# A change to a kernel

A Trainium2 kernel in raw Bass. Each change is traced through the code before it is run; then its result is given, and at the end why.

## The inputs

From the reference program:

~~~python
D_MODEL = 1024
BATCH = 1
SEQ = 256
DEPTH = 2
GRID_W = 64
NA_HEADS = 8
NA_HEAD_DIM = 64
NA_WIDTH = NA_HEADS * NA_HEAD_DIM
NA_ROWS = 8
NA_COLS = 16
Q_BLOCK_COLS = 16
KEY_BAND_COLS = Q_BLOCK_COLS + NA_COLS
N_COL_BLOCKS = GRID_W // Q_BLOCK_COLS
F_GROUPS = 4
F_GROUP_DIM = 128
F_WIDTH = F_GROUPS * F_GROUP_DIM
IN_COLS = 3 * NA_WIDTH + F_WIDTH + 2 * D_MODEL
D_FF = 2816
RMS_EPS = 1e-6
D_MIX = D_MODEL
N_MIXERS = 4
D_GROUP = D_MIX // N_MIXERS
MLA_HEADS = 4
MLA_Q_RANK = D_MODEL // 4
MLA_KV_RANK = D_MODEL // 8
MLA_NOPE = 64
MLA_ROPE = 32
MLA_V = D_GROUP // MLA_HEADS
ROPE_THETA = 10000.0
CONV_WIDTH = 3
CONV_CH = D_GROUP
POOL_WINDOWS = (2, 4, 8, 16)
POOL_GROUPS = len(POOL_WINDOWS)
POOL_CH = D_GROUP // POOL_GROUPS
SWA_HEADS = 4
SWA_KV_HEADS = 2
SWA_HEAD_DIM = D_GROUP // SWA_HEADS
SWA_WINDOW = 128
BLOCK = 128
D_FF_2 = -(-8 * D_MODEL // (3 * 256)) * 256
D_IN = sum(IN_SPLITS)
_drawn_inputs = setup_inputs
def setup_inputs(seed=0):
    out = dict(first_inputs(seed))
    for name, value in second_inputs(seed + 1).items():
        if name != "x":
            out[name + "_2"] = value
    return out
def setup_inputs(seed=0):
    import zlib
    import numpy as np
    out = dict(_drawn_inputs(seed))
    spreads = {}
    factors = {}
    for name, (base, spread) in spreads.items():
        noise = np.random.default_rng([zlib.crc32(name.encode()), seed]).standard_normal(out[name].shape)
        drawn = base * np.exp(spread * noise) if base else spread * noise
        out[name] = __import__('jax').numpy.asarray(drawn.astype(out[name].dtype))
    for name, factor in factors.items():
        out[name] = (out[name] * factor).astype(out[name].dtype)
    return out
~~~

## The kernel

This version passes the check below. Parts that the changes do not touch are left out, as marked.

~~~python
from contextlib import ExitStack
import numpy as np
import concourse.bass as bass
from concourse import mybir
F32 = mybir.dt.float32
F32R = mybir.dt.float32r
ACT = mybir.ActivationFunctionType
ALU = mybir.AluOpType
AX = mybir.AxisListType
P = 128
D = 1024
T = 256
TT = T // P
# ... lines 14 to 19 stand in the diff
BANK = 512
UNIT = 4 * BANK
SLOTS = 3
GRID_W, NA_H, NA_D, NA_COLS = 64, 8, 64, 16
GRID_H = T // GRID_W
RPB_R, RPB_C = 15, 31
NA_SCALE = NA_D ** -0.5
NA_DR = 2 * GRID_H - 1
# ... lines 28 to 95 left out
    return out
class Signals:
# ... lines 98 to 105 stand in the diff
        self.gain_m_landed = sem("gain_m_landed")
        self.gain_f_landed = sem("gain_f_landed")
# ... lines 108 to 116 left out
        self.x_written0 = sem("x_written0")
# ... lines 118 to 126 left out
        self.ffn_t0_done = sem("ffn_t0_done")
# ... lines 128 to 133 left out
        self.mixa_t0_done = sem("mixa_t0_done")
# ... lines 135 to 160 left out
        self.mixb_t0_done = sem("mixb_t0_done")
# ... lines 162 to 195 left out
        self.mla_scores = sem("mla_scores")
# ... lines 197 to 219 left out
def build(nc, a, out):
    with ExitStack() as ctx:
# ... lines 222 to 224 left out
            return ctx.enter_context(nc.psum_tensor(name, [P, BANK], F32))
        s = Signals(lambda name: ctx.enter_context(nc.semaphore(name)))
# ... lines 227 to 233 stand in the diff
        x = sb("x", [P, TT, D])
        xn = sb("xn", [P, TT, D])
# ... lines 236 to 239 left out
        gain_a = sb("gain_a", [P, D])
        gain_m = sb("gain_m", [P, D])
        gain_f = sb("gain_f", [P, D])
# ... lines 243 to 262 left out
        squared = area(12288, D)
        gate = area(0, TT, 2 * D)
        q_nat, k_nat = area(4096, TT, BANK), area(5120, TT, BANK)
# ... lines 266 to 270 left out
        oTh, oTl, fTh, fTl = bTh[:, 0:4, :], bTl[:, 0:4, :], bTh[:, 4:8, :], bTl[:, 4:8, :]
# ... lines 272 to 300 left out
        pg = [[psum(f"pg{i}{t}") for t in range(TT)] for i in range(2)]
        acc = [psum(f"acc{i}") for i in range(4)]
# ... lines 303 to 328 left out
        def _(sp):
            def dram(t, offset, *dims):
                return bass.AP(tensor=a[t].tensor, offset=offset, ap=[list(d) for d in dims])
            def load(slot, rnd, pieces):
                sp.wait_ge(s.w_lo_ready, unit(slot, rnd) + 1)
                assert len(pieces) == 2
                for dst, src in pieces:
                    sp.dma_start(dst, src).then_inc(raw_landed[slot], 16)
            def rows(name, offset, pitch, slot, at, k, n):
                dst = raw[:, slot, at:at + k * n].rearrange("p (k n) -> p k n", k=k)
                return dst, dram(name, offset, (pitch, P), (pitch * P, k), (1, n))
            def broadcast(dst, name, offset, n, sem):
                sp.dma_start(dst, dram(name, offset, (0, P), (1, n))).then_inc(sem, 16)
            def block_units(name, l, pitch, width, col, n, first, rnd):
                for half in range(2):
                    i = first + half
                    at = l * (D * pitch) + half * (4 * P * pitch) + col
                    load(i % SLOTS, rnd + i // SLOTS,
                         [rows(name, at + 2 * u * P * pitch, pitch, i % SLOTS, 2 * u * n, 2, n) for u in range(2)])
            def ffn(w_in, w_out, l, rnd, breaks=((0, None),)):
                def gate_up(slots, rnds, j):
                    for half in range(2):
                        at = l * (D * 2 * F) + half * (4 * P * 2 * F) + j * FB
                        dst = raw[:, slots[half], :].rearrange("p (k n) -> p k n", k=4)
                        load(slots[half], rnds[half],
                             [(dst[:, :, u * FB:(u + 1) * FB], dram(w_in, at + u * F, (2 * F, P), (2 * F * P, 4), (1, FB)))
                              for u in range(2)])
                def down(slot, r, j):
                    at = l * (F * D) + j * (FB * D)
                    load(slot, r, [rows(w_out, at + k * P * D, D, slot, k * D, 1, D) for k in range(2)])
                gate_up((0, 1), (rnd, rnd), 0)
                for (begin, other), (end, _) in zip(breaks, (*breaks[1:], (STEPS - 1, None))):
                    if other:
                        other()
                    with sp.Fori(begin, end) as j:
# ... lines 364 to 366 left out
            with sp.Fori(0, DEPTH) as l:
                (r1, _, _, _), (r2, _, _, _) = ffn_stages_a(l)
                sp.wait_ge(s.xn_ready1, 8 * l + 1)
                def gain():
                    broadcast(gain_a[:, :], "ffn1_norm", l * D, D, s.gain_a_landed)
                def gains():
                    broadcast(gain_m[:, :], "mix_norm", l * D, D, s.gain_m_landed)
                    broadcast(gain_f[:, :], "ffn2_norm", l * D, D, s.gain_f_landed)
                    sp.dma_start(consts_a[:, :], a["consts_a"]).then_inc(s.consts_a_landed, 16)
                def gate_biases():
                    for t in range(TT):
                        broadcast(gate[:, t, :], "mix_gate_bias", l * 2 * D, 2 * D, s.gate_bias_landed)
                def attention_bias():
                    sp.wait_ge(s.rpb_spread, 16 * DEPTH * NA_DR)
                    for t in range(TT):
                        for r in range(2):
                            first = GRID_H - 1 - (2 * t + r)
                            src = bass.AP(tensor=spread.tensor,
                                          offset=l * (GRID_W * NA_H * NA_DR * GRID_W) + first * GRID_W,
                                          ap=[[NA_H * NA_DR * GRID_W, GRID_W], [NA_DR * GRID_W, NA_H], [1, T]])
                            sp.dma_start(bias[GRID_W * r:GRID_W * (r + 1), t, :, :], src).then_inc(s.bias_landed, 16)
                ffn("ffn1_w_in", "ffn1_w_out", l, r1, ((0, gain), (2, gains), (4, gate_biases), (6, attention_bias)))
# ... lines 389 to 391 left out
                for i, name in ((16, "f_w_out"), (17, "f_w_out"), (18, "na_w_out"), (19, "na_w_out")):
                    n = i % 2
                    load(i % SLOTS, rm + i // SLOTS,
                         [rows(name, l * (BANK * D) + 2 * u * P * D + n * BANK, D, i % SLOTS, 2 * u * BANK, 2, BANK)
                          for u in range(2)])
                for n in range(2):
                    block_units("mix_w_o", l, D, 0, n * BANK, BANK, 20 + 2 * n, rm)
                ffn("ffn2_w_in", "ffn2_w_out", l, r2)
            sp.wait_ge(s.xn_ready1, 8 * DEPTH - 1)
            broadcast(gain_m[:, :], "final_norm", 0, D, s.gain_m_landed)
            sp.dma_start(consts_b[:, 0:CB_COLS], a["consts_b"]).then_inc(s.consts_b_landed, 16)
            with sp.Fori(0, DEPTH) as l:
                rm, _, _ = mixb_stage(l)
                sp.wait_ge(s.xn_ready1, 8 * DEPTH + 6 * l + 1)
                broadcast(gain_a[:, :], "attn_norm_2", l * D, D, s.gain_a_landed)
                block_units("w_in_2", l, B_IN, 0, 0, C_COLS, 0, rm)
                broadcast(gain_f[:, :], "ffn_norm_2", l * D, D, s.gain_f_landed)
# ... lines 409 to 417 left out
                block_units("w_in_2", l, B_IN, 0, 928, BANK, 6, rm)
# ... lines 419 to 425 stand in the diff
                    slot, at = (11 + i) % SLOTS, (2 * l + 1 - i // 2) * (4 * P * D) + (i % 2) * BANK
                    load(slot, rm + (11 + i) // SLOTS,
                         [rows("w_o_2", at + 2 * u * P * D, D, slot, 2 * u * BANK, 2, BANK) for u in range(2)])
                rf, _, _, _ = ffn_stage_b(l)
                ffn("w_gate_up_2", "w_down_2", l, rf)
            sp.wait_ge(s.xn_ready1, 8 * DEPTH + 6 * DEPTH - 1)
            broadcast(gain_m[:, :], "final_norm_2", 0, D, s.gain_m_landed)
            last_round = B_START + DEPTH * B_ROUNDS - 1
            for slot in range(2):
                sp.wait_ge(s.w_lo_ready, unit(slot, last_round) + 4)
                sp.sem_inc(raw_landed[slot], 32)
            for t in range(TT):
                sp.wait_ge(s.final_done, t + 1)
                sp.dma_start(out[0, tok(t), :], xn[:, t, :]).then_inc(s.out_stored, 16)
            sp.wait_ge(s.out_stored, 16 * TT)
        @block.gpsimd
        def _(pool):
# ... lines 443 to 449 left out
            def rsqrt(mean, sums, result, n, ready, ms_sem, out_sem, count):
                pool.wait_ge(ready, count)
                pool.tensor_tensor(sums, mean, eps[:, 0:n], ALU.add).then_inc(ms_sem, 1)
                pool.wait_ge(ms_sem, count)
# ... lines 454 to 496 left out
        def _(act_e):
            def spread_table():
                rpb = a["na_rpb"].tensor
                with nc.allow_non_contiguous_dma(reason="rows of 64 keys"):
                    for l in range(DEPTH):
                        for dr in range(NA_DR):
                            row = (l * NA_H * RPB_R + (dr + 8 - GRID_H)) * RPB_C + RPB_C // 2
                            src = bass.AP(tensor=rpb, offset=row, ap=[[RPB_R * RPB_C, NA_H], [-1, GRID_W], [1, GRID_W]])
                            act_e.dma_start(spread[l, :, :, dr * GRID_W:(dr + 1) * GRID_W].rearrange("q h k -> h q k"), src).then_inc(s.rpb_spread, 16)
            def refill(slot, rnd):
                u = unit(slot, rnd)
                act_e.wait_ge(s.unit_done, u + 1)
# ... lines 509 to 515 stand in the diff
                                 accum_out=ss[:, t:t + 1]).then_inc(s.sq_ready, 1)
            def transposed_hi(t, o):
# ... lines 518 to 520 left out
                                     ACT.Copy).then_inc(s.xT_hi_ready, 1)
            def begin(rnd, n, o):
# ... lines 523 to 531 stand in the diff
                def silu(t, par):
                    act_e.activation(sg[:, t, :], pg[par][t][:, 0:FB], ACT.Silu, scale=rstd[:, t:t + 1]).then_inc(s.silu_ready, 1)
                act_e.wait_ge(s.ffn_t0_done, STEPS * f + 1)
                silu(0, 0)
                refill(0, rnd + 1)
                act_e.wait_ge(s.unit_done, unit(1, rnd) + 4)
                silu(1, 0)
                def product_hi(j, par):
                    act_e.wait_ge(s.actT_tr, STEPS * f + j + 1)
                    act_e.activation(bTh[:, 2 * par:2 * par + 2, :], pg[par][0][:, :].rearrange("p (c n) -> p c n", c=2),
                                     ACT.Copy).then_inc(s.actT_hi, 1)
                with act_e.Fori(0, (STEPS - 1) // 2) as jj:
                    for par in range(2):
                        j = 2 * jj + par
                        product_hi(j, par)
                        refill(1, rnd + j + 1)
                        act_e.wait_ge(s.ffn_t0_done, STEPS * f + j + 2)
                        silu(0, 1 - par)
                        refill(2, rnd + j + 1)
                        act_e.wait_ge(s.unit_done, unit(0, rnd + j + 1) + 4)
                        silu(1, 1 - par)
                        refill(0, rnd + j + 2)
# ... lines 554 to 556 left out
            def mixer_a(l):
                rnd, r, o = mixa_stage(l)
                begin(rnd, r, o)
                def refills(*units):
                    for i in units:
                        refill(i % SLOTS, rnd + i // SLOTS)
                def block_done(b, t):
                    if t == 0:
                        act_e.wait_ge(s.mixa_t0_done, 14 * l + b + 1)
                    else:
                        act_e.wait_ge(s.unit_done, unit(0, rnd) + 2 * b + 1 + 4)
                for b, (dst, sem) in enumerate(((q_nat, s.qk_sb), (k_nat, s.qk_sb), (v_nat, s.v_sb))):
# ... lines 569 to 578 left out
                def sigmoid(g, t):
                    act_e.wait_ge(s.gate_added, 8 * l + 2 * g + t + 1)
# ... lines 581 to 587 stand in the diff
                    if 1 <= i <= 8:
                        probs_T(i - 1)
# ... lines 590 to 606 left out
                    if i == 8:
                        for g in range(3):
                            for t in range(TT):
# ... lines 610 to 616 stand in the diff
                refills(20, 21)
                transposed_hi(0, o + 1)
                transposed_hi(1, o + 1)
                refills(22, 23, 24)
            def mixer_b(l):
                rnd, r, o = mixb_stage(l)
                begin(rnd, r, o)
                def refills(*units):
                    for i in units:
                        refill(i % SLOTS, rnd + i // SLOTS)
                def done(b, i, t):
                    if t == 0:
                        act_e.wait_ge(s.mixb_t0_done, 8 * l + b + 1)
# ... lines 630 to 641 left out
                    copy(sw_nat[:, t, :], pg[1][t][:, :], s.sw_sb, rstd[:, t:t + 1])
                sw_copy(0)
# ... lines 644 to 652 stand in the diff
                    act_e.activation(mk[:, t, :].rearrange("p (h c) -> p h c", h=MLA_H)[:, :, 0:NOPE], heads[:, :, 0:NOPE], ACT.Copy)
                    copy(mv[:, t, :].rearrange("p (h c) -> p h c", h=MLA_H), heads[:, :, NOPE:], s.knope_sb)
# ... lines 655 to 689 left out
                def group_square(n, g, t, ready, count):
                    act_e.wait_ge(ready, count)
# ... lines 692 to 697 left out
                def pair_hi(k, t):
                    half = 1 - k
                    act_e.wait_ge(s.tr_done, 4 * (o + 1) + 2 * k + t + 1)
                    act_e.activation(xTh[:, 4 * half:4 * half + 4, tok(t)], pair_bank(t)[:, :].rearrange("p (c n) -> p c n", c=4),
# ... lines 702 to 729 left out
                refills(12)
                mla_exp(2)
# ... lines 732 to 740 stand in the diff
                refills(14)
                pair_hi(1, 0)
# ... lines 743 to 749 stand in the diff
            with act_e.Fori(0, DEPTH) as l:
                for m, (rnd, f, n, o) in enumerate(ffn_stages_a(l)):
# ... lines 752 to 762 left out
        @block.vector
        def _(v):
# ... lines 765 to 775 stand in the diff
                    v.wait_ge(s.xT_hi_ready, 4 * o + 2 * t + b + 1)
                    part = slice(4 * b, 4 * b + 4)
                    v.tensor_tensor(xTl[:, part, tok(t)], pg[b][t][:, :].rearrange("p (c n) -> p c n", c=4),
                                    f32(xTh[:, part, tok(t)]), ALU.subtract).then_inc(s.xT_lo_ready, 1)
            def residual(t, n, bank, factor):
                part = x[:, t, n * BANK:(n + 1) * BANK]
                v.scalar_tensor_tensor(part, bank[:, :], factor, part, ALU.mult, ALU.add).then_inc(x_written[t], 1)
            def begin(rnd, n, o, gain):
                if gain:
                    operand(n, 0, *gain)
# ... lines 786 to 793 stand in the diff
                def product(t, par, j):
                    v.wait_ge(s.silu_ready, 2 * STEPS * f + 2 * j + t + 1)
                    v.scalar_tensor_tensor(act[:, t, :], pg[par][t][:, FB:2 * FB], rstd[:, t:t + 1], sg[:, t, :],
                                           ALU.mult, ALU.mult).then_inc(s.act_ready, 1)
                product(0, 0, 0)
                refill(0, rnd + 1)
                product(1, 0, 0)
                def product_lo(j, par):
                    v.wait_ge(s.actT_hi, STEPS * f + j + 1)
                    part = slice(2 * par, 2 * par + 2)
                    v.tensor_tensor(bTl[:, part, :], pg[par][0][:, :].rearrange("p (c n) -> p c n", c=2),
                                    f32(bTh[:, part, :]), ALU.subtract).then_inc(s.actT_lo, 1)
                with v.Fori(0, (STEPS - 1) // 2) as jj:
                    for par in range(2):
                        j = 2 * jj + par
                        product_lo(j, par)
                        refill(1, rnd + j + 1)
                        product(0, 1 - par, j + 1)
                        refill(2, rnd + j + 1)
                        product(1, 1 - par, j + 1)
                        refill(0, rnd + j + 2)
                product_lo(STEPS - 1, 0)
                def add(t, n2):
                    if t == 1 and n2 == 1:
                        v.wait_ge(s.unit_done, unit(2, rnd + STEPS - 1) + 4)
                    else:
                        v.wait_ge(s.ffn_sum_done, 3 * f + 2 * t + n2 + 1)
                    residual(t, n2, acc[2 * t + n2], factor)
                if not next_gain:
                    for t in range(TT):
                        for n2 in range(2):
                            add(t, n2)
# ... lines 826 to 839 stand in the diff
                def refills(*units):
                    for i in units:
                        refill(i % SLOTS, rnd + i // SLOTS)
                def done(b, i, t):
                    if t == 0:
                        v.wait_ge(s.mixa_t0_done, 14 * l + b + 1)
# ... lines 846 to 848 left out
                def heads_T(n, dst, t, bank):
                    v.wait_ge(s.qkT_tr, 4 * l + n + 1)
                    v.tensor_copy(dst[:, :, tok(t)], bank[:, :].rearrange("p (c n) -> p c n", c=4)).then_inc(s.qkT_sb, 1)
                for n, dst in enumerate((qT, kT)):
                    for t in range(TT):
                        heads_T(2 * n + t, dst, t, acc[2 * n + t])
# ... lines 855 to 870 left out
                def normalise(t):
                    v.wait_ge(s.na_exp, 8 * l + 4 * t + 4)
                    v.reciprocal(na_inv[:, t, :], na_sum[:, t, :]).then_inc(s.na_rinv, 1)
                    v.wait_ge(s.na_rinv, 2 * l + t + 1)
                    v.wait_ge(s.na_o_done, 8 * l + 4 * t + 4)
                    v.tensor_tensor(o_nat[:, t, :].rearrange("p (h c) -> p h c", h=NA_H),
# ... lines 877 to 887 stand in the diff
                        g = (i - 2) // 2
                        v.wait_ge(s.fT_hi, 4 * l + g + 1)
                        v.tensor_tensor(fTl[:, g, :], acc[1][:, 0:T], f32(fTh[:, g, :]), ALU.subtract).then_inc(s.fT_lo, 1)
                def mixed(n, t, g, bank):
                    return gate[:, t, g * D + n * BANK:g * D + (n + 1) * BANK]
# ... lines 893 to 897 left out
                def from_attention(n, t):
                    done(10 + n, 18 + n, t)
                    part = mixed(n, t, 0, None)
                    v.tensor_tensor(part, acc[(1, 3, 0, 2)[2 * n + t]][:, :], part, ALU.mult).then_inc(s.mix_na_ready, 1)
                    v.wait_ge(s.mix_na_ready, 4 * l + 2 * n + t + 1)
# ... lines 903 to 910 stand in the diff
                for t in range(TT):
                    v.wait_ge(s.oT_hi, 2 * l + t + 1)
                    v.tensor_tensor(oTl[:, :, tok(t)], acc[2 * t][:, :].rearrange("p (c n) -> p c n", c=4),
                                    f32(oTh[:, :, tok(t)]), ALU.subtract).then_inc(s.oT_lo, 1)
                from_fourier(1, 0)
                from_fourier(1, 1)
# ... lines 917 to 945 stand in the diff
                def refills(*units):
                    for i in units:
                        refill(i % SLOTS, rnd + i // SLOTS)
                def done(b, i, t):
                    if t == 0:
                        v.wait_ge(s.mixb_t0_done, 8 * l + b + 1)
                    else:
# ... lines 953 to 965 stand in the diff
                                    f32(cTh[:, :, tok(t)]), ALU.subtract).then_inc(s.cT_lo, 1)
# ... lines 967 to 994 left out
                def mla_max(i):
                    n, keys, h0, t = units_b[i]
                    v.wait_ge(s.mla_scores, 3 * l + i + 1)
# ... lines 998 to 1037 left out
                def pair_lo(k, t):
                    half = 1 - k
                    part = slice(4 * half, 4 * half + 4)
# ... lines 1041 to 1069 left out
                refills(12)
                conv_in(1)
# ... lines 1072 to 1080 stand in the diff
                scale_pair(1)
                refills(14)
                pair_lo(1, 0)
                pair_lo(1, 1)
                for n in range(2):
# ... lines 1086 to 1096 stand in the diff
                    v.wait_ge(s.rstd_ready, 2 * n + t + 1)
                    v.scalar_tensor_tensor(dst[:, t, :], x[:, t, :], rstd[:, t:t + 1], gain_m[:, :], ALU.mult, ALU.mult)\
                        .then_inc(sems[t], step)
            v.sem_inc(s.w_lo_ready, SLOTS)
# ... lines 1101 to 1109 stand in the diff
                mixer_a(l, (gain_f, s.gain_f_landed, 16 * l + 16))
                ffn(*second, 0.5)
            final(6, 16 * (DEPTH + 1), x, x_written, 2)
# ... lines 1113 to 1117 left out
        def _(pe):
            def product(dst, pairs, first=True, last=True):
                for i, (xh, xl, wh, wl) in enumerate(pairs):
                    pe.matmul(dst, xh, wh, start=first and i == 0, stop=False)
# ... lines 1122 to 1126 left out
            def transposes(t, b, o):
                pe.wait_ge(xn_ready[t], 2 * o + b + 2)
                for c in range(4):
                    at = (4 * b + c) * P
                    tr = pe.transpose(pg[b][t][:, c * P:(c + 1) * P], xn[:, t, at:at + P], ident[:, :])
                tr.then_inc(s.tr_done, 1)
# ... lines 1133 to 1136 left out
            def half_block(t, half, slot, rnd, n, bank, amid=None, first=0):
                if t == 0:
                    split_ready(slot, rnd)
                for k0 in range(0, 4, 2):
                    if k0 and amid:
                        amid()
# ... lines 1143 to 1154 stand in the diff
                        mm.then_inc(t0_sem, 1)
            def first_block(slots, rnds, n, banks, t0_sem, o):
                operand_ready(0, 0, o)
                half_block(0, 0, slots[0], rnds[0], n, banks[0])
                transposes(1, 0, o)
                operand_ready(0, 1, o)
                half_block(0, 1, slots[1], rnds[1], n, banks[0], amid=lambda: transposes(1, 1, o)).then_inc(t0_sem, 1)
                for half in range(2):
                    operand_ready(1, half, o)
                    half_block(1, half, slots[half], rnds[half], n, banks[1]).then_inc(s.unit_done, 1)
            def first_tile(o):
                for b in range(2):
                    transposes(0, b, o)
            def ffn(rnd, f, n, o, alone):
                if alone[0]:
                    first_tile(o)
                first_block((0, 1), (rnd, rnd), BANK, pg[0], s.ffn_t0_done, o)
                def turn(j, par):
                    pe.wait_ge(s.act_ready, 2 * STEPS * f + 2 * j + 2)
                    for t in range(TT):
                        for c in range(2):
                            tr = pe.transpose(pg[par][0][:, c * T + t * P:c * T + (t + 1) * P], act[:, t, c * P:(c + 1) * P], ident[:, :])
                    tr.then_inc(s.actT_tr, 1)
                def added(t, par, slot, n2, k, first, last):
                    return product(acc[2 * t + n2][:, :], [(bTh[:, 2 * par + k, tok(t)], bTl[:, 2 * par + k, tok(t)],
                                                            *weights(slot, k * D + n2 * BANK, BANK))], first=first, last=last)
                def down(j, par, slot, r, first):
                    pe.wait_ge(s.actT_lo, STEPS * f + j + 1)
                    split_ready(slot, r)
                    for t in range(TT):
                        for k in range(2):
                            for n2 in range(2):
                                mm = added(t, par, slot, n2, k, first and k == 0, False)
                        if t == 0:
                            turn(j + 1, 1 - par)
                    mm.then_inc(s.unit_done, 1)
                def last_down(slot, r):
                    pe.wait_ge(s.actT_lo, STEPS * f + STEPS)
                    split_ready(slot, r)
                    for t in range(TT):
                        for n2 in range(2):
                            for k in range(2):
                                mm = added(t, 0, slot, n2, k, False, k == 1)
                            if t == 0 or n2 == 0:
                                mm.then_inc(s.ffn_sum_done, 1)
                            if t == 1:
                                if n2 == 1:
# ... lines 1202 to 1211 stand in the diff
                step(STEPS - 2, 1)
                last_down(2, rnd + STEPS - 1)
            def mixer_a(l):
# ... lines 1215 to 1222 stand in the diff
                    for t in range(TT):
                        pe.wait_ge(s.qk_sb, 4 * l + 2 * n + t + 1)
                        for c in range(4):
# ... lines 1226 to 1232 stand in the diff
                    if i >= 1:
                        pe.wait_ge(s.na_biased, 8 * l + i)
# ... lines 1235 to 1275 left out
                for i in range(10):
                    b, t = 3 + i // 2, i % 2
                    sl, rn = slots(2 * b)
# ... lines 1279 to 1284 left out
                    for half in range(2):
                        mm = half_block(t, half, sl[half], rn[half], BANK, pg[b % 2][t])
                        if t == 1:
                            mm.then_inc(s.unit_done, 1)
                    if t == 0:
                        mm.then_inc(s.mixa_t0_done, 1)
# ... lines 1291 to 1293 left out
                        attend(i - 2)
                    if 1 <= i <= 8:
# ... lines 1296 to 1304 stand in the diff
                def attention_T(t):
                    pe.wait_ge(s.na_o_sb, 2 * l + t + 1)
# ... lines 1307 to 1325 stand in the diff
                    return ((i % SLOTS, (i + 1) % SLOTS), (rnd + i // SLOTS, rnd + (i + 1) // SLOTS))
                first_tile(o)
                first_block(*slots(0), C_COLS, pg[0], s.mixb_t0_done, o)
                def latents_T():
                    for t in range(TT):
                        pe.wait_ge(s.cn_ready, 2 * l + t + 1)
# ... lines 1332 to 1338 stand in the diff
                for t in range(TT):
                    mm = product(acc[t][:, 0:nq], [(cTh[:, k, tok(t)], cTl[:, k, tok(t)], *weights(1, k * nq, nq)) for k in range(2)])
                    mm.then_inc(s.mixb_t0_done if t == 0 else s.unit_done, 1)
                split_ready(2, rnd + 1)
                for t in range(TT):
                    mm = product(acc[2 + t][:, :], [(cTh[:, 2, tok(t)], cTl[:, 2, tok(t)], *weights(2, 0, BANK))])
                    mm.then_inc(s.mixb_t0_done if t == 0 else s.unit_done, 1)
# ... lines 1346 to 1370 left out
                def mla_scores(i):
                    n, keys, h0, t = units_b[i]
                    if i == 0:
                        pe.wait_ge(s.mlaT_q_sb, 2 * l + 2)
                        pe.wait_ge(s.mlaT_k_sb, 2 * l + 2)
                    else:
                        pe.wait_ge(s.mla_biased, 3 * l + i)
                    for e in range(n):
                        mm = pe.matmul(acc[0][:, e * keys:(e + 1) * keys], mqT[0:MLA_D, h0 + e, tok(t)],
                                       mkT[0:MLA_D, h0 + e, 0:keys], start=True, stop=True)
                    mm.then_inc(s.mla_scores, 1)
# ... lines 1382 to 1420 left out
                def mla_heads_T():
                    for src, banks in ((mq, (acc[0], acc[2])), (mk, pg[1])):
                        if src is mk:
                            pe.wait_ge(s.krot_ready, 2 * l + 2)
                        for t in range(TT):
                            for h in range(MLA_H):
                                tr = pe.transpose(banks[t][0:MLA_D, h * P:(h + 1) * P], src[:, t, h * MLA_D:(h + 1) * MLA_D], ident[:, :])
# ... lines 1428 to 1458 left out
                for i in range(8):
                    b, t, half = i // 4, (i // 2) % 2, i % 2
                    u = (6, 9)[b] + half
                    mm = half_block(t, half, u % SLOTS, rnd + u // SLOTS, BANK, pg[b][t], sw_operands if i == 0 else None)
                    if t == 1:
                        mm.then_inc(s.unit_done, 1)
                    elif half == 1:
                        mm.then_inc(s.mixb_t0_done, 1)
                    if i == 0:
                        sw_heads_T()
                    if i == 1:
# ... lines 1470 to 1478 stand in the diff
                        sw_scores(2)
                    if i == 4:
                        mla_probs_T(0)
                        mla_scores(1)
# ... lines 1483 to 1488 left out
                    if i == 6:
                        sw_attend(2)
                        mla_probs_T(1)
                        mla_scores(2)
# ... lines 1493 to 1496 left out
                def pair_T(k, t):
                    half = 1 - k
# ... lines 1499 to 1502 left out
                    for c in range(4):
                        at = (4 * half + c) * P
                        tr = pe.transpose(pair_bank(t)[:, c * P:(c + 1) * P], xn[:, t, at:at + P], ident[:, :])
                    tr.then_inc(s.tr_done, 1)
                def project(i, t, amid=None):
# ... lines 1508 to 1510 left out
                    mm = half_block(t, 1 - k, u % SLOTS, rnd + u // SLOTS, BANK, out_b[n][t], amid, first=1)
                    if t == 1:
                        mm.then_inc(s.unit_done, 1)
                    elif k == 1:
                        mm.then_inc(s.mixb_t0_done, 1)
# ... lines 1516 to 1528 left out
            pe.sem_inc(s.unit_done, SLOTS)
            pe.wait_ge(s.ident_ready, 1)
            with pe.Fori(0, DEPTH) as l:
                first, second = ffn_stages_a(l)
                ffn(*first, alone=(True, False))
# ... lines 1534 to 1541 left out
def kernel(**inputs):
# ... lines 1543 to 1549 left out
    out = nc.dram_tensor("out", (1, T, D), F32, kind="ExternalOutput").ap()
# ... lines 1551 to 1553 left out
~~~

## The check

Each version is built for the chip and then run in the instruction-level simulator with its race detector on. The run must end, and the outputs must be finite and agree with the reference within bounds. A version can fail by a data race, a semaphore race, a deadlock, NaN or inf, wrong values, a read of memory that it has not written, or a refusal by the build. The simulator fills memory that was never written with NaN and refuses most reads of bytes that still belong to an earlier tile.

## Change 1, to the kernel above

~~~diff
--- before.py
+++ after.py
@@ -14,6 +14,7 @@
 KC = D // P
 DEPTH = 2
 EPS = 1e-6
+LOADED = 16
 F = 2816
 FB = 256
 STEPS = F // FB
@@ -98,8 +99,6 @@
     def __init__(self, sem):
         self.consts_a_landed = sem("consts_a_landed")
         self.consts_b_landed = sem("consts_b_landed")
-        self.x_landed0 = sem("x_landed0")
-        self.x_landed1 = sem("x_landed1")
         self.rpb_spread = sem("rpb_spread")
         self.bias_landed = sem("bias_landed")
         self.gain_a_landed = sem("gain_a_landed")
@@ -227,7 +226,6 @@
         raw_landed = [ctx.enter_context(nc.semaphore(f"raw_landed{i}")) for i in range(SLOTS)]
         x_written = [s.x_written0, s.x_written1]
         xn_ready = [s.xn_ready0, s.xn_ready1]
-        x_landed = [s.x_landed0, s.x_landed1]
         raw = sb("raw", [P, SLOTS, UNIT])
         whi = sb("whi", [P, SLOTS, UNIT], F32R)
         wlo = sb("wlo", [P, SLOTS, UNIT], F32R)
@@ -419,7 +417,7 @@
                 load(8 % SLOTS, rm + 2, [
                     (raw[0:PC, 2, u * 2 * PC:(u + 1) * 2 * PC].rearrange("p (g n) -> p g n", g=2),
                      dram("pool_w_2", l * (4 * PC * PC) + u * 2 * PC * PC, (PC, PC), (PC * PC, 2), (1, PC))) for u in range(2)])
-                sp.wait_ge(x_written[1], 16)
+                sp.wait_ge(x_written[1], LOADED + 14)
                 broadcast(gain_m[:, :], "mix_norm_2", l * D, D, s.gain_m_landed)
                 block_units("w_in_2", l, B_IN, 0, 416, BANK, 9, rm)
                 for i in range(4):
@@ -509,7 +507,7 @@
                 act_e.wait_ge(raw_landed[slot], 32 * (rnd + 1))
                 act_e.activation(whi[:, slot, :], raw[:, slot, :], ACT.Copy).then_inc(s.w_hi_ready, 1)
             def squares(n, t):
-                act_e.wait_ge(x_written[t], 2 * n + 2)
+                act_e.wait_ge(x_written[t], LOADED + 2 * n)
                 if t == 1:
                     act_e.wait_ge(s.sq_ready, 2 * n + 1)
                 act_e.activation(squared, x[:, t, :], ACT.Square, scale=D ** -0.5,
@@ -523,9 +521,9 @@
                 refill(1, rnd)
                 transposed_hi(0, o)
                 squares(n, 0)
+                refill(2, rnd)
                 transposed_hi(1, o)
                 squares(n, 1)
-                refill(2, rnd)
                 act_e.wait_ge(s.rstd_ready, 2 * n + 2)
             def ffn(rnd, f, n, o):
                 begin(rnd, n, o)
@@ -581,7 +579,8 @@
                     part = gate[:, t, g * BANK:(g + 1) * BANK]
                     act_e.activation(part, part, ACT.Sigmoid).then_inc(s.gate_sig, 1)
                 for i in range(10):
-                    refills(i + 8)
+                    if i < 9:
+                        refills(i + 8)
                     if i < 2:
                         block_done(3, i)
                         copy(uf[:, i, :], pg[1][i][:, :], s.uf_sb, rstd[:, i:i + 1])
@@ -610,7 +609,7 @@
                                 sigmoid(g, t)
                 for t in range(TT):
                     sigmoid(3, t)
-                refills(18, 19)
+                refills(17, 18, 19)
                 for t in range(TT):
                     act_e.wait_ge(s.oT_tr, 2 * l + t + 1)
                     copy(oTh[:, :, tok(t)], acc[2 * t][:, :].rearrange("p (c n) -> p c n", c=4), s.oT_hi)
@@ -644,9 +643,8 @@
                 for t in range(TT):
                     act_e.wait_ge(s.cT_tr, 2 * l + t + 1)
                     copy(cTh[:, :, tok(t)], acc[t][:, 0:3 * P].rearrange("p (c n) -> p c n", c=3), s.cT_hi)
-                refills(5)
+                refills(5, 6)
                 sw_copy(1)
-                refills(6)
                 for t in range(TT):
                     done(3, 5, t)
                     heads = acc[2 + t][:, :].rearrange("p (h c) -> p h c", h=MLA_H)
@@ -732,9 +730,9 @@
                 out_gate_copy(1)
                 mla_probs_T(2)
                 group_square(4, 0, 0, s.mla_o_sb, 2 * l + 1)
-                refills(13)
                 pair_hi(0, 0)
                 pair_hi(0, 1)
+                refills(13)
                 group_square(5, 0, 1, s.mla_o_sb, 2 * l + 2)
                 group_square(6, 1, 0, s.conv_sb, l + 1)
                 group_square(7, 1, 1, s.conv_sb, l + 1)
@@ -743,7 +741,7 @@
                 pair_hi(1, 1)
                 refills(15)
             for t in range(TT):
-                act_e.dma_start(x[:, t, :], bass.AP(tensor=a["x"].tensor, offset=t * P * D, ap=[[D, P], [1, D]])).then_inc(x_landed[t], 16)
+                act_e.dma_start(x[:, t, :], bass.AP(tensor=a["x"].tensor, offset=t * P * D, ap=[[D, P], [1, D]])).then_inc(x_written[t], LOADED)
                 if t == 0:
                     refill(0, 0)
             spread_table()
@@ -765,11 +763,11 @@
             def refill(slot, rnd):
                 v.wait_ge(s.w_hi_ready, unit(slot, rnd) + 1)
                 v.tensor_tensor(wlo[:, slot, :], raw[:, slot, :], f32(whi[:, slot, :]), ALU.subtract).then_inc(s.w_lo_ready, 1)
-            def operand(n, t, gain, landed, count, halves=(0, 1)):
+            def operand(n, t, gain, landed, count, half=None):
                 v.wait_ge(landed, count)
-                for b in halves:
+                for b in range(2) if half is None else (half,):
                     part = slice(b * BANK, (b + 1) * BANK)
-                    v.wait_ge(x_written[t], 2 * n + b + 1)
+                    v.wait_ge(x_written[t], LOADED + 2 * n - (half == 0))
                     v.tensor_tensor(xn[:, t, part], x[:, t, part], gain[:, part], ALU.mult).then_inc(xn_ready[t], 1)
             def transposed_lo(t, o, halves=(0, 1)):
                 for b in halves:
@@ -786,8 +784,10 @@
                     transposed_lo(0, o)
                     refill(1, rnd)
                     operand(n, 1, *gain)
+                    refill(2, rnd)
                 transposed_lo(1, o)
-                refill(2, rnd)
+                if not gain:
+                    refill(2, rnd)
                 v.wait_ge(s.rstd_ready, 2 * n + 2)
             def ffn(rnd, f, n, o, factor, gain=None, next_gain=None):
                 begin(rnd, n, o, gain)
@@ -826,14 +826,14 @@
                     return
                 for n2 in range(2):
                     add(0, n2)
-                    operand(n + 1, 0, *next_gain, halves=(n2,))
+                    operand(n + 1, 0, *next_gain, half=n2)
                 add(1, 0)
-                operand(n + 1, 1, *next_gain, halves=(0,))
+                operand(n + 1, 1, *next_gain, half=0)
                 transposed_lo(0, o + 1, halves=(0,))
                 refill(1, rnd + STEPS)
                 transposed_lo(0, o + 1, halves=(1,))
                 add(1, 1)
-                operand(n + 1, 1, *next_gain, halves=(1,))
+                operand(n + 1, 1, *next_gain, half=1)
             def mixer_a(l, next_gain):
                 rnd, r, o = mixa_stage(l)
                 begin(rnd, r, o, None)
@@ -877,11 +877,12 @@
                                     acc[3][:, :].rearrange("p (h c) -> p h c", h=NA_H),
                                     na_inv[:, t, :].unsqueeze(2).to_broadcast([P, NA_H, NA_D]), ALU.mult).then_inc(s.na_o_sb, 1)
                 for i in range(10):
-                    refills(i + 8)
+                    if i == 6:
+                        normalise(0)
+                    if i < 9:
+                        refills(i + 8)
                     if i >= 2:
                         add_gate_bias((i - 2) // 2, i % 2)
-                    if i == 6:
-                        normalise(0)
                     if i < 8:
                         softmax_max(i)
                     if i >= 2 and i % 2 == 1:
@@ -903,8 +904,8 @@
                     v.wait_ge(s.mix_f_ready, 4 * l + 4)
                     full = xn[:, t, n * BANK:(n + 1) * BANK]
                     v.tensor_tensor(full, full, part, ALU.add).then_inc(xn_ready[t], 1)
-                refills(18)
                 normalise(1)
+                refills(17, 18)
                 from_fourier(0, 0)
                 from_fourier(0, 1)
                 refills(19)
@@ -917,29 +918,29 @@
                 refills(20)
                 from_attention(0, 0)
                 from_attention(0, 1)
-                refills(21)
                 from_attention(1, 0)
                 transposed_lo(0, o + 1, halves=(0,))
+                refills(21)
+                transposed_lo(0, o + 1, halves=(1,))
                 from_attention(1, 1)
-                transposed_lo(0, o + 1, halves=(1,))
                 transposed_lo(1, o + 1)
                 refills(22)
                 done(12, 21, 0)
                 residual(0, 0, acc[0], 1.0)
-                operand(r + 1, 0, *next_gain, halves=(0,))
+                operand(r + 1, 0, *next_gain, half=0)
                 refills(23)
                 done(12, 21, 1)
                 residual(1, 0, acc[2], 1.0)
-                operand(r + 1, 1, *next_gain, halves=(0,))
+                operand(r + 1, 1, *next_gain, half=0)
                 refills(24)
                 done(13, 23, 0)
                 residual(0, 1, acc[1], 1.0)
-                operand(r + 1, 0, *next_gain, halves=(1,))
+                operand(r + 1, 0, *next_gain, half=1)
                 transposed_lo(0, o + 2)
                 refills(25)
                 done(13, 23, 1)
                 residual(1, 1, acc[3], 1.0)
-                operand(r + 1, 1, *next_gain, halves=(1,))
+                operand(r + 1, 1, *next_gain, half=1)
             def mixer_b(l, next_gain):
                 rnd, r, o = mixb_stage(l)
                 begin(rnd, r, o, (gain_a, s.gain_a_landed, 16 * (DEPTH + l) + 16))
@@ -953,13 +954,14 @@
                         v.wait_ge(s.unit_done, unit(0, rnd) + i + 4)
                 v.wait_ge(s.small_landed, 80 * l + 80)
                 v.wait_ge(s.consts_b_landed, 16)
-                for t in range(TT):
-                    refills(3 + t)
+                refills(3)
+                for t in range(TT):
                     v.wait_ge(s.c_rstd, 2 * l + t + 1)
                     for i, (c0, c1) in enumerate(((0, QR), (QR, QR + KVR))):
                         last = v.scalar_tensor_tensor(c_nat[:, t, c0:c1], c_nat[:, t, c0:c1], c_r[:, t, i:i + 1], small[:, c0:c1],
                                                       ALU.mult, ALU.mult)
                     last.then_inc(s.cn_ready, 1)
+                refills(4)
                 for t in range(TT):
                     v.wait_ge(s.cT_hi, 2 * l + t + 1)
                     v.tensor_tensor(cTl[:, :, tok(t)], acc[t][:, 0:3 * P].rearrange("p (c n) -> p c n", c=3),
@@ -1072,9 +1074,9 @@
                 v.wait_ge(s.gain_m_landed, 16 * (DEPTH + 1) + 16 * l + 16)
                 scale_pair(0)
                 mla_out(1)
-                refills(13)
                 pair_lo(0, 0)
                 pair_lo(0, 1)
+                refills(13)
                 v.wait_ge(s.conv_done, l + 1)
                 v.tensor_tensor(y[:, :, GD:2 * GD], pg[1][1][:, :].rearrange("p (t c) -> p t c", t=TT), out_gate[:, :, :],
                                 ALU.mult).then_inc(s.conv_sb, 1)
@@ -1086,11 +1088,13 @@
                     for t in range(TT):
                         done(6 + n, 13 + n, t)
                         residual(t, n, out_b[n][t], 1.0)
-                        operand(r + 1, t, *next_gain, halves=(n,))
+                        operand(r + 1, t, *next_gain, half=n)
+                        if t == 0 and n == 0:
+                            refills(15)
                         if t == 0 and n == 1:
-                            transposed_lo(0, o + 2)
-                        if n == 0:
-                            refills(15 + t)
+                            transposed_lo(0, o + 2, halves=(0,))
+                            refills(16)
+                            transposed_lo(0, o + 2, halves=(1,))
             def final(n, count, dst, sems, step):
                 v.wait_ge(s.gain_m_landed, count)
                 for t in range(TT):
@@ -1101,9 +1105,6 @@
             for t in range(TT):
                 v.sem_inc(xn_ready[t], 1)
             refill(0, 0)
-            for t in range(TT):
-                v.wait_ge(x_landed[t], 16)
-                v.sem_inc(x_written[t], 2)
             with v.Fori(0, DEPTH) as l:
                 (first, second) = ffn_stages_a(l)
                 ffn(*first, 0.5, gain=(gain_a, s.gain_a_landed, 16 * l + 16), next_gain=(gain_m, s.gain_m_landed, 16 * l + 16))
@@ -1143,12 +1144,12 @@
                     pairs = [(xTh[:, 4 * half + k, tok(t)], xTl[:, 4 * half + k, tok(t)], *weights(slot, k * n, n)) for k in (k0, k0 + 1)]
                     mm = product(bank[:, 0:n], pairs, first=half == first and k0 == 0, last=half != first and k0 == 2)
                 return mm
-            def full_block(slots, rnds, n, banks, t0_sem, between=None, before=(1, 1)):
+            def full_block(slots, rnds, n, banks, t0_sem, before=None, amid=None):
                 for t in range(TT):
                     for half in range(2):
-                        if between and (t, half) == before:
-                            between()
-                        mm = half_block(t, half, slots[half], rnds[half], n, banks[t])
+                        if before and (t, half) in before:
+                            before[t, half]()
+                        mm = half_block(t, half, slots[half], rnds[half], n, banks[t], (amid or {}).get((t, half)))
                         if t == 1:
                             mm.then_inc(s.unit_done, 1)
                     if t == 0:
@@ -1202,10 +1203,10 @@
                                     mm.then_inc(s.unit_done, 1)
                                 if not alone[1]:
                                     transposes(0, n2, o + 1)
-                def step(j, par, between=None, first=False):
-                    full_block((2, 0), (rnd + j, rnd + j + 1), BANK, pg[1 - par], s.ffn_t0_done, between, (0, 1))
+                def step(j, par, amid=None, first=False):
+                    full_block((2, 0), (rnd + j, rnd + j + 1), BANK, pg[1 - par], s.ffn_t0_done, amid=amid)
                     down(j, par, 1, rnd + j + 1, first)
-                step(0, 0, lambda: turn(0, 0), first=True)
+                step(0, 0, {(0, 1): lambda: turn(0, 0)}, first=True)
                 with pe.Fori(0, (STEPS - 3) // 2) as jj:
                     step(2 * jj + 1, 1)
                     step(2 * jj + 2, 0)
@@ -1215,8 +1216,8 @@
                 rnd, r, o = mixa_stage(l)
                 def slots(i):
                     return ((i % SLOTS, (i + 1) % SLOTS), (rnd + i // SLOTS, rnd + (i + 1) // SLOTS))
-                def in_block(b, between=None):
-                    full_block(*slots(2 * b), BANK, pg[b % 2], s.mixa_t0_done, between)
+                def in_block(b, before=None):
+                    full_block(*slots(2 * b), BANK, pg[b % 2], s.mixa_t0_done, before)
                 first_block(*slots(0), BANK, pg[0], s.mixa_t0_done, o)
                 in_block(1)
                 def heads_T(src, n):
@@ -1226,7 +1227,7 @@
                             tr = pe.transpose(acc[2 * n + t][:, c * P:(c + 1) * P], src[:, t, c * P:(c + 1) * P], ident[:, :])
                         tr.then_inc(s.qkT_tr, 1)
                 heads_T(q_nat, 0)
-                in_block(2, lambda: heads_T(k_nat, 1))
+                in_block(2, {(1, 1): lambda: heads_T(k_nat, 1)})
                 def scores(i):
                     t, hp = i // 4, i % 4
                     rows = slice(64 * (hp % 2), 64 * (hp % 2) + 64)
@@ -1296,9 +1297,11 @@
                         probs_T(i - 1)
                     if i >= 2:
                         (dft_positions, dft_channels)[i % 2]((i - 2) // 2)
-                def out_projection(i, idx, src_h, src_l, banks):
+                def out_projection(i, idx, src_h, src_l, banks, between=None):
                     split_ready(i % SLOTS, rnd + i // SLOTS)
                     for t in range(TT):
+                        if t == 1 and between:
+                            between()
                         mm = product(banks[t][:, :], [(src_h[:, k, tok(t)], src_l[:, k, tok(t)], *weights(i % SLOTS, k * BANK, BANK))
                                                       for k in range(4)])
                         mm.then_inc(s.mixa_t0_done if t == 0 else s.unit_done, 1)
@@ -1307,19 +1310,19 @@
                     for c in range(4):
                         tr = pe.transpose(acc[2 * t][:, c * P:(c + 1) * P], o_nat[:, t, c * P:(c + 1) * P], ident[:, :])
                     tr.then_inc(s.oT_tr, 1)
+                attention_T(0)
                 pe.wait_ge(s.fT_lo, 4 * l + 4)
                 pe.wait_ge(s.gate_added, 8 * l + 6)
                 out_projection(16, 8, fTh, fTl, pg[0])
-                attention_T(0)
                 attention_T(1)
                 pe.wait_ge(s.gate_added, 8 * l + 8)
                 out_projection(17, 9, fTh, fTl, pg[1])
                 pe.wait_ge(s.oT_lo, 2 * l + 2)
                 out_projection(18, 10, oTh, oTl, (acc[1], acc[3]))
-                out_projection(19, 11, oTh, oTl, (acc[0], acc[2]))
-                first_tile(o + 1)
+                out_projection(19, 11, oTh, oTl, (acc[0], acc[2]), lambda: transposes(0, 0, o + 1))
+                transposes(0, 1, o + 1)
                 first_block(*slots(20), BANK, (acc[0], acc[2]), s.mixa_t0_done, o + 1)
-                full_block(*slots(22), BANK, (acc[1], acc[3]), s.mixa_t0_done, lambda: first_tile(o + 2))
+                full_block(*slots(22), BANK, (acc[1], acc[3]), s.mixa_t0_done, {(1, 1): lambda: first_tile(o + 2)})
             def mixer_b(l):
                 rnd, r, o = mixb_stage(l)
                 def slots(i):
@@ -1332,7 +1335,7 @@
                         for c in range(3):
                             tr = pe.transpose(acc[t][:, c * P:(c + 1) * P], c_nat[:, t, c * P:(c + 1) * P], ident[:, :])
                         tr.then_inc(s.cT_tr, 1)
-                full_block(*slots(2), BANK, pg[1], s.mixb_t0_done, latents_T, (1, 0))
+                full_block(*slots(2), BANK, pg[1], s.mixb_t0_done, {(1, 0): latents_T})
                 pe.wait_ge(s.cT_lo, 2 * l + 2)
                 split_ready(1, rnd + 1)
                 nq = MLA_H * MLA_D
@@ -1470,9 +1473,9 @@
                         sw_scores(0)
                         mla_heads_T()
                     if i == 2:
+                        mla_scores(0)
                         sw_probs_T(0)
                         sw_scores(1)
-                        mla_scores(0)
                     if i == 3:
                         sw_attend(0)
                         sw_probs_T(1)
~~~

### Trace

**1. Hunks in order.**
- `LOADED = 16` is added. `x_landed0/1` go. The `x` loads now increment `x_written[t]` by 16.
- SP: the `x_written[1]` wait goes from 16 to 30.
- ACT: `squares` waits for `LOADED + 2*n`. In `begin`, `refill(2)` comes before `transposed_hi(1)`. In `mixer_a`, unit 17 moves behind the loop. In `mixer_b`, unit 6 comes before `sw_copy(1)` and unit 13 after `pair_hi(0, 1)`.
- V: `operand` takes `half` and a new count. `refill(2)` is earlier when there is a gain. `normalise(0)` precedes unit 14. Units 17, 18, 21, 4, 13 and 16 move. The `x_landed` waits and the `sem_inc` of 2 go.
- PE: `full_block` takes the dictionaries `before` and `amid`. `turn(0, 0)` is in the middle of a half block. `attention_T(0)` moves ahead of projection 16 (acc[0]). `transposes(0, 0, o + 1)` is inside projection 19 (pg[0][0]). `mla_scores(0)` moves ahead of `sw_probs_T(0)` (acc[0]).

**2. Do the `x_written` counts hold?** The base was 2 and is now 16. Each of stages 0 to 5 adds two residuals per tile, so stage n starts at 16 + 2n. `squares(0)` waits for 16, and `squares(6)` for 28. `final(6, ...)` adds 2 and gives 30, which equals SP's `LOADED + 14`. In `mixer_b` with l=0, n=7 and the wait is 30. For `half=0` at stage n+1 the wait is 16 + 2(n+1) - 1 = 17 + 2n, reached by the first residual after 16 + 2n. `half=1` waits for 18 + 2n. With `half=None`, `half == 0` is False and the wait is 16 + 2n. These counts match.

**3. Can another increment stand in for the DMA's?** The Trainium skill says that only the full 16 of a DMA means all data landed. Before V's first residual on tile t, V has passed `operand(0, t, ...)`, which waits for 16. No residual can fill a partial DMA count. ACT's `squares(0, t)` waits for the same full 16. The semaphore has one DMA and starts from zero. The removed V waits covered V's own reads of `x` and, through the removed `sem_inc`, ACT's; the reads of `x` now wait directly. Closed by `v.wait_ge(x_written[t], LOADED + 2 * n - (half == 0))`.

**4. Can the earlier unit 2 in `begin` hang?** ACT's `refill(2, rnd)` waits for `unit_done` at u+1 = 3rnd+3, the end of slot 2's earlier round, given the initial three. `last_down(2, ...)` increments it before the next block. Slot 2's load waits for w_lo 3rnd+3, also the earlier round. In SP's `ffn`, units 0 and 1 and `gain()` precede it, with no wait on tile 1's transpose. With a gain, V runs `operand(n, 1)` before `refill(2)`, so PE's `transposes(1, 0)` can go on. Without a gain, V still refills after `transposed_lo(1)`, while ACT only runs ahead. The load of unit 2 in `mixer_b` is in left-out lines. For the printed lines there is no cycle.

**5. `turn(0, 0)` amid a half block.** `full_block((2, 0), ...)` writes pg[1]. At (0, 1) it passes `split_ready(0, rnd+1)`, multiplies k0=0, then calls `turn` at k0=2. V's order is `product(0,0,0)`, `refill(0, rnd+1)`, `product(1,0,0)`. ACT refills that slot after `silu(0, 0)`, once first_block finishes unit 0. Nothing waits for `turn`. It writes pg[0][0] after `act_ready` reaches 2, so both products have read the bank. The open sum is in pg[1][0], another bank, so a transpose's `first_mm` cannot clear its bits.

**6. `mixer_a`, loop end.** Trip i=0 refills 8, i=6 refills 14, i=8 refills 16, i=9 none. Then both engines take 17, 18, 19 in order. `normalise(0)` at i=6 needs `attend(3)`, which PE issues at i=5 with units 10 and 11; V has done through 13. At the end, `normalise(1)` needs `attend(7)` from i=9, whose blocks use units 14 and 15, so not 17. ACT's 17 waits for unit 14 and its 18 for unit 15, both finished at PE's i=9. Its 19 waits for unit 16, projected after `attention_T(0)`. That needs `na_o_sb` 2l+1 from i=6. Projection 17 needs V's refill 17, which follows `normalise(1)`, and `attention_T(1)` needs just that normalise. The chain ends.

**7. Is acc[0] free for the earlier `attention_T(0)`?** The wait left before it is for `o_nat` from i=6, so the later `fT_lo` wait no longer covers acc[0]. Printed late readers are acc[1] (`fTl`) and acc[3] (`normalise`). Score and probability banks are in left-out lines; PE's last `attend(7)` at i=9 consumes the last probabilities, after their scores and transposes were read. `dft_channels` at i=9 likewise consumes the last `dft_positions` result. The printed lines show no reader of acc[0] left over. Projection 19 overwrites acc[0] only after `oT_lo` 2l+2.

**8. Projection 19 with a transpose between tiles.** `transposes(0, 0, o+1)` waits for xn_ready[0] = 2(o+1)+2, from `from_attention(0, 0)`, which needs only unit 18's tile 0. V before that needs `refills(20)`; ACT's unit 20 waits for unit 17's completion. There is no dependence on projection 19's tile 1. pg[0][0] was read by `from_fourier(0, 0)` earlier in V, with `mix_f_ready` 4l+4 waited for before the xn increment. `transposes(0, 1)` needs `from_attention(1, 0)`, which reads acc[0] after tile 0 of 19. first_block writes acc[0] only after that.
V then does lo half 0, `refills(21)`, lo half 1, `from_attention(1, 1)`. Unit 21's ACT part waits for unit 18 and precedes `transposed_hi(0)`. PE's half block (0, 1) gets unit 21 and lo half 1, then its `amid` transpose waits for `from_attention(1, 1)`, which needs finished unit 19. acc[2] is rewritten after that. No cycle, and the tr_done order (0,0),(0,1),(1,0),(1,1) stays.

**9. `mixer_b` refills.** V: 3, both `c_nat` scalings, 4, then `cTl`. PE's second block uses 2 and 3; the latents need no unit 4. ACT's 6 waits for unit 3, finished by PE with nothing from `sw_copy(1)`; its load waits for lo 3. Unit 13 holds the other row half of `w_o_2`, used after the pair-0 operands; pair_hi(0) does not need it, and ACT's 13 waits for unit 10. Units 15 and 16 stay in order at V: 16 now sits between the two lo halves at n=1, t=0. ACT does `refill(1)` before `transposed_hi(0)`, so lo half 0 already implies unit 16's hi part. Tile 1's last operand comes after; PE needs it only at the `amid` of first_block.

**10. `mla_scores(0)` first.** It waits for `mlaT_q_sb` and `mlaT_k_sb` 2l+2. acc[0] held `mq` transposes, which the q wait shows copied. Could the copies sit behind a copy of `sw_probs_T(0)` on ACT or V? `mla_heads_T()` was issued at i=1, ahead of it, but the order of the consumers is in left-out lines. Nothing printed makes such a cycle.

**11. Callers.** `in_block(2, {(1, 1): ...})`, `{(1, 0): latents_T}` and `{(0, 1): ...}` preserve the former positions, apart from the intended `amid`. `.get((t, half))` fills `half_block`'s seventh parameter, `amid`.

**12. Weighing.** No fault is found. The riskiest new access is ACT's and V's read of `x` on a semaphore shared by DMA and residuals, closed by the full wait of 16 before any residual. The remaining risks are consumer order around `mla_scores(0)` and bank use before `attention_T(0)`. The forecast is a pass.

Verdict before the run: it passes the check (chance of passing: 79 in 100).

### Result

The version passed the check.

## Why change 1 passed

A near version failed with a semaphore race:

~~~text
SemaphoreRace: DVE (I-2661) waits for semaphore $116 x_written0 >= 15, which can be met part-way through Activation (I-1379) (incremented it to 16): on hardware the wait may pass before all of it has landed.
~~~

From that version to this one (the hunks that bear on the fault; 3 others are left out):

~~~diff
--- before.py
+++ after.py
@@ -764,9 +764,9 @@
                 v.wait_ge(s.w_hi_ready, unit(slot, rnd) + 1)
                 v.tensor_tensor(wlo[:, slot, :], raw[:, slot, :], f32(whi[:, slot, :]), ALU.subtract).then_inc(s.w_lo_ready, 1)
-            def operand(n, t, gain, landed, count, halves=(0, 1)):
+            def operand(n, t, gain, landed, count, half=None):
                 v.wait_ge(landed, count)
-                for b in halves:
+                for b in range(2) if half is None else (half,):
                     part = slice(b * BANK, (b + 1) * BANK)
-                    v.wait_ge(x_written[t], LOADED + 2 * n + b - 1)
+                    v.wait_ge(x_written[t], LOADED + 2 * n - (half == 0))
                     v.tensor_tensor(xn[:, t, part], x[:, t, part], gain[:, part], ALU.mult).then_inc(xn_ready[t], 1)
             def transposed_lo(t, o, halves=(0, 1)):
~~~

The easiest place to break is the first read of `x` at stage 0. The load now signals `x_written[t]` itself: `.then_inc(x_written[t], LOADED)`. The old `x_landed` wait of 16, followed by V's `sem_inc` of 2, is gone, so `operand` has to wait for the whole increment.

The near version waited for `LOADED + 2 * n + b - 1`. With n=0 and b=0 that is 15, the value in the message, "x_written0 >= 15, which can be met part-way through" the Activation increment to 16. The Activation instruction is the `act_e.dma_start` of `x`; the DVE wait is the one before `tensor_tensor(xn...)`.

This version subtracts 1 only for `half == 0`. Only the calls after a first residual pass that, and there the semaphore already stands at 16 or more. The initial call has `half=None` and waits 16 for both halves. The smallest `half=0` wait is 17, at stage 1.

The message says that a wait met part-way through the increment may pass before all of it has landed. The Trainium skill's DMA page gives the reason: the counts come from SDMA engines that finish independently, and only the full 16 says the data landed. In the kernel before the change, the separate `x_landed` semaphore and its full wait gave that protection.

The trace in hindsight. The forecast was right. Steps 2 and 3 decided it: the waits are 16 + 2n for `half=None` and 17 + 2n at stage n+1 for `half=0`, and every first read waits for the full 16. SP's 30 is 16 + 14.

Step 5 is false where it says "Nothing waits for `turn`": `product_hi` waits `actT_tr` for STEPS*f + j + 1. The conclusion stands, since ACT's `refill(0, rnd + 1)` and both `silu` calls come earlier. The step is also wrong that both products read pg[0][0]: `product(0, 0, 0)` reads it and `product(1, 0, 0)` reads pg[0][1]. The `act_ready` wait covers both, so the bank is free all the same.

Steps 4, 7 and 10 rested partly on left-out lines: the `mixer_b` load of unit 2, the bank readers before `attention_T(0)`, and consumer order around `mla_scores(0)`. The pass settles those doubts for the simulator; on a chip they are not run.

To carry over. When a DMA's completion and later single increments share one semaphore, compute the smallest value each wait can ask for, the first stage included, and check that none lies strictly inside the DMA's 16.
